# A change to a kernel

A Trainium2 kernel in raw Bass. Each change is traced through the code before it is run; then its result is given, and at the end why.

## The inputs

From the reference program:

~~~python
D_MODEL = 1024
BATCH = 1
SEQ = 512
DEPTH = 2
N_MEM = 256
D_FF = 2816
EPS = 1e-6
ROPE_THETA = 10000.0
GLA_HEADS = 4
GLA_DK = 64
GLA_DV = 128
GLA_RANK = 16
GLA_TAU = 16.0
GLA_CHUNK = 64
GLA_WIDTH = GLA_HEADS * GLA_DV
S5_GROUP = 16
S5_WIDTH = D_MODEL - GLA_WIDTH
S5_GROUPS = S5_WIDTH // S5_GROUP
S5_STATE = 64
S5_DT_MIN = 0.001
S5_DT_MAX = 0.1
ATT_HEADS = 8
ATT_KV_HEADS = 2
ATT_HEAD_DIM = D_MODEL // ATT_HEADS
IDX_HEADS = 8
IDX_DIM = 64
TOPK_MAX = 256
Q_BLOCK = 128
XA_HEADS = 4
XA_HEAD_DIM = D_MODEL // XA_HEADS
N_EVEN = (DEPTH + 1) // 2
N_ODD = DEPTH // 2
EV_SIZES = (GLA_HEADS * GLA_DK, GLA_HEADS * GLA_DK, GLA_WIDTH, GLA_WIDTH, GLA_RANK, S5_WIDTH)
OD_SIZES = (ATT_HEADS * ATT_HEAD_DIM, ATT_KV_HEADS * ATT_HEAD_DIM, ATT_KV_HEADS * ATT_HEAD_DIM,
            IDX_HEADS * IDX_DIM, IDX_DIM, IDX_HEADS)
EV_IN = sum(EV_SIZES)
OD_IN = sum(OD_SIZES)
kernel_name = "hybrid_gla_s5_dsa_macaron_memxattn"
~~~

The reference program's inputs, by name, type and shape:

~~~text
x: float32 [1, 512, 1024]
mem: float32 [1, 256, 1024]
positions: int32 [1, 512]
ffn1_norm: float32 [2, 1024]
ffn1_w_gate: float32 [2, 1024, 2816]
ffn1_w_up: float32 [2, 1024, 2816]
ffn1_w_down: float32 [2, 2816, 1024]
mix_norm: float32 [2, 1024]
ev_w_in: float32 [1, 1024, 2064]
ev_w_out: float32 [1, 1024, 1024]
gla_w_alpha: float32 [1, 16, 256]
gla_b_alpha: float32 [1, 256]
gla_norm: float32 [1, 128]
s5_lambda_re: float32 [1, 32, 64]
s5_lambda_im: float32 [1, 32, 64]
s5_log_dt: float32 [1, 32]
s5_B_re: float32 [1, 32, 64, 16]
s5_B_im: float32 [1, 32, 64, 16]
s5_C_re: float32 [1, 32, 16, 64]
s5_C_im: float32 [1, 32, 16, 64]
s5_D: float32 [1, 32, 16]
s5_w_glu: float32 [1, 512, 512]
s5_b_glu: float32 [1, 512]
od_w_in: float32 [1, 1024, 2120]
od_w_out: float32 [1, 1024, 1024]
xa_norm: float32 [2, 1024]
mem_norm: float32 [1024]
xa_wq: float32 [2, 1024, 1024]
xa_wk: float32 [2, 1024, 1024]
xa_wv: float32 [2, 1024, 1024]
xa_wo: float32 [2, 1024, 1024]
ffn2_norm: float32 [2, 1024]
ffn2_w_gate: float32 [2, 1024, 2816]
ffn2_w_up: float32 [2, 1024, 2816]
ffn2_w_down: float32 [2, 2816, 1024]
final_norm: float32 [1024]
~~~

## The kernel

This version passes the check below. Parts that the changes do not touch are left out, as marked.

~~~python
from contextlib import ExitStack
import numpy as np
import concourse.bass as bass
from concourse import mybir
F32 = mybir.dt.float32
F32R = mybir.dt.float32r
I32 = mybir.dt.int32
ALU = mybir.AluOpType
ACT = mybir.ActivationFunctionType
AX = mybir.AxisListType
P = 128
T = 512
# ... lines 13 to 16 left out
FC = FF // P
EPS = 1e-6
BLK = 1024
# ... lines 20 to 56 left out
def od_bank(u):
    return [1, 0][u] if u < 2 else BANKS[u % 4 - 2]
# ... lines 59 to 61 left out
XQ_AT = [109, 299]
LONE = XQ_AT[0] - 1
OD_AT, OD_TILES = 257, 15
OD_V_KS = [range(0, 3), range(3, 6), range(6, 8)]
N_BLOCKS = 381
BANKS = [2, 4, 3, 5]
DOWN_BANKS = [0, 2, 4, 3, 5, 6, 7, 1]
DOWN_FIRST = [5, 6, 7, 0, 1, 2, 3, 4]
DOWN_FIRST_SEVEN = [5, 6, 0, 1, 2, 7, 3, 4]
SSQ_BANK = 0
MEAN_BANK, Y_BANKS = 3, (1, 7)
Y_POOL = (6, 7)
RCOL_BANK = [6, 7]
GLU_BANKS = [0, 1, 0, 1]
OUT_CHUNKS = [(1, k) for k in range(4, 8)] + [(0, k) for k in range(4)]
EV_V_BANKS = [2, 3, 0, 4]
GO_BANKS = [2, 4, 6, 7]
def kv_bank(l, t):
    if l:
        return 1
    return [5, 3][t % 2] if t < 8 else [5, 6, 7, 6][(t - 8) // 2]
KV_FREE_0 = {8: ("kv_out", 7), 10: ("gla_o", 3), 12: ("gla_o", 4), 14: ("kv_out", 10)}
def kv_free(l, t):
    if l and t == 0:
        return ("idx_acc", len(LOGITS))
    if l:
        return ("kv_out", 12 + t if t < 8 else 20 + (t - 8) // 2) if t < 8 or t % 2 == 0 else None
    return ("kv_out", t - 1) if 2 <= t < 8 else KV_FREE_0.get(t)
TAP_BANKS = [1, 0, 1]
WARM = 11
# ... lines 92 to 102 stand in the diff
HALF_T = T // 2
XQ_BASE, OD_BASE = [13, 36], 21
PAIRS = FFN_AT + XQ_AT + [EV_AT, OD_AT]
_SPLITS = [("n0", 8), ("h0", FC), ("n1", 8), ("y", 4), ("glu", 4), ("gla", 4), ("n2", 8), ("xa0", 8),
           ("n3", 8), ("h1", FC), ("n4", 8), ("h2", FC), ("n5", 8), ("att", 8), ("n6", 8), ("xa1", 8),
           ("n7", 8), ("h3", FC)]
BEFORE = {name: sum(n for _, n in _SPLITS[:i]) for i, (name, _) in enumerate(_SPLITS)}
X_LO_NORM = [BEFORE[f"n{i}"] for i in range(8)]
X_LO_HID = [BEFORE[f"h{i}"] for i in range(4)]
X_LO_GLA, X_LO_Y, X_LO_GLU, X_LO_ATT = (BEFORE[i] for i in ("gla", "y", "glu", "att"))
X_LO_XA = [BEFORE["xa0"], BEFORE["xa1"]]
OD_ORDER = [14, 10, 11, 12, 13] + list(range(10))
LOGITS = [(qb, hd + e) for qb, hd in ((3, 0), (2, 0), (3, 2), (2, 2), (3, 4), (2, 4), (3, 6), (2, 6),
                                      (1, 0), (1, 2), (1, 4), (1, 6)) for e in range(2)]
LOGIT_TILES = range(3, 9)
LOGIT_CHUNKS = (1, 5)
WI = IDX_HEADS
UNITS = [(g, qb) for qb in (0, 3, 2, 1) for g in range(2)]
FILL_BEHIND = (0, 1, 2, 3, 6)
UNIT_TR = [sum(qb + 1 for _, qb in UNITS[:i + 1]) for i in range(len(UNITS))]
V_GAIN = 0
V_MEMG = 72
V_GLAN = 80
V_BALPHA = 81
V_D = 83
V_BGLU = 87
V_LRE, V_LIM, V_LDT = 91, 107, 123
# ... lines 130 to 163 left out
def seven_of(f, p):
    return SEVEN_BEFORE[f] + p - SEVEN[f]
def seven_at(f):
    return sorted(SEVEN).index(f)
def is_seven(b):
    return any(FFN_AT[f] + 2 * at <= b < FFN_AT[f] + 2 * FC for f, at in SEVEN.items())
def sevens_before(b):
    return sum(is_seven(x) for x in range(b))
def build_trunk(nc, xT, memT, pos, vecs, w_alpha, s5b, s5bt, s5c, blocks, mats, mask, rows, stream, out):
    with ExitStack() as ctx:
# ... lines 174 to 215 left out
        def area(at, n=T):
# ... lines 217 to 231 left out
        def split_p(hd, mc, part):
            return X[hd // 2][:, 4 + 2 * (hd % 2) + mc, part, :]
        def split_v(hd, part):
            chunk = X[0][:, 2 + hd, part, :] if hd < 2 else X[1][:, hd - 2, part, :]
# ... lines 236 to 249 left out
        def unit(f, name, part):
            return WU[:, seven_units(f)[name][part], :]
        def weight_sum(name):
            return t3[:] if name == "T3" else ps[:, SUM_BANKS[name], :]
        def gate_up(p):
            g, u = (ps[:, BANKS[2 * (p % 2) + e], :] for e in range(2))
# ... lines 256 to 263 left out
        def held(f, name, part):
            at = SEVEN_HELD[name]
            return X[1 - NORM_TO[FFN_NORM[f]]][:, at:at + 2, part, :].rearrange("p a (e t) -> p a e t", e=2)
        def held_chunk(f, name, part, k):
            e = k % 2
            return X[1 - NORM_TO[FFN_NORM[f]]][:, SEVEN_HELD[name] + k // 2, part, e * HALF_T:(e + 1) * HALF_T]
        block = ctx.enter_context(nc.Block())
        @block.sync
        def _(sp):
            def load(b, s, half):
                c = slice(half * HALF, (half + 1) * HALF)
                src = stream[b] if isinstance(b, int) else stream[bass.ds(b, 1)].rearrange("a p n -> p (a n)")
# ... lines 276 to 296 left out
            def plain(first, end):
                n = (end - first) // 2
                with sp.Fori(0, n) as i:
# ... lines 300 to 305 left out
            def seven(f, p):
                g, u, n = FFN_AT[f] + 2 * p, FFN_AT[f] + 2 * p + 1, 3 * (seven_of(f, p) - 1)
                again = p > SEVEN[f]
# ... lines 309 to 325 left out
            for f in sorted(SEVEN):
                plain(first, FFN_AT[f] + 2 * SEVEN[f])
                for p in range(SEVEN[f], FC + 1):
# ... lines 329 to 335 left out
        def _(pool):
# ... lines 337 to 372 left out
            def seven_prepare(f, p):
# ... lines 374 to 382 left out
                if (f, p) == (2, SEVEN[2]):
# ... lines 384 to 393 left out
            while b < N_BLOCKS:
                if is_seven(b):
                    f = max(g for g in SEVEN if FFN_AT[g] < b)
                    for p in range(SEVEN[f], FC):
                        if p - 2 >= SEVEN[f]:
# ... lines 399 to 411 left out
        def _(pe):
# ... lines 413 to 456 left out
            def tile(b, t, x, free=None, beside=None):
                slot, bank = t
                pe.wait_ge(S("half_split"), b + 1)
                if free is not None:
                    pe.wait_ge(*free)
                for k in range(KC):
                    if k == KC // 2:
                        m.then_inc(S("half_done"), 1)
                        pe.wait_ge(split_ready, b + 1)
                    if beside is not None:
                        beside(k)
                    m = tile_k(bank, slot, x, k, k == 0, k == KC - 1)
                m.then_inc(S("block_done"), 1)
            def project(n, at, nt, x, free_sem, free_base, per, waits0, waits1, between=None, beside=None):
# ... lines 471 to 474 left out
                for k in range(KC):
                    if k == KC // 2 and n:
                        pe.wait_ge(split_ready, at + 2)
                    if n == 0 and k == 0:
                        pe.wait_ge(S("x_hi"), 1)
                        for t in range(2):
# ... lines 481 to 483 left out
                            for s in range(2):
                                pe.matmul(ps[:, BANKS[t], :], W[:, t, s, 0:P], X[x][:, 0, 0, :],
                                          start=(s == 0), stop=False)
                        pe.wait_ge(S("x_lo"), 1)
                        for t in range(2):
                            pe.matmul(ps[:, BANKS[t], :], W[:, t, 0, 0:P], X[x][:, 0, 1, :], start=False, stop=False)
                        continue
                    pe.wait_ge(S("x_lo"), X_LO_NORM[n] + k + 1)
                    for t in range(min(2, nt)):
# ... lines 493 to 496 left out
                        m = tile_k(BANKS[t], (at + t) % 2, x, k, k == 0, k == KC - 1)
# ... lines 498 to 500 left out
                            m.then_inc(S("block_done"), 1)
                if beside is not None:
                    beside(0)
                for s, v in waits1:
                    pe.wait_ge(s, v)
                for t in (2, 3):
                    mean_at = (2, 7) if n == 0 else (2, 4)
                    tile(at + t, ((at + t) % 2, BANKS[t]), x,
                         beside=lambda k: mean_square(n) if (t, k) == mean_at else
                         memory_norm(1) if (n, t, k) == (4, 2, 6) else None)
                    if beside is not None:
                        beside(t - 1)
                full, first = (nt - 4) // 4, 1
                if per == 2 and nt <= 8:
                    for t in range(4, nt):
                        tile(at + t, ((at + t) % 2, BANKS[t % 4]), x,
                             (S("up_ready") if t % 2 else S("gate_ready"), free_base + t // 2 - 1))
                    return
                if between is not None:
                    for t in range(4, 8):
                        free = [(S("gate_ready"), free_base + 1), (S("up_ready"), free_base + 1),
                                (free_sem, free_base + 2), (free_sem, free_base + 2)][t - 4]
                        tile(at + t, ((at + t) % 2, BANKS[t % 4]), x, free)
                    between()
                    first = 2
                if full >= first:
                    with pe.Fori(first, 1 + full) as i:
                        for t in range(4):
                            need = (i * 2 + (t // 2 - 1) if per == 2 else i * 4 + (t - 3)) + free_base
                            tile(i * 4 + (at + t), ((at + t) % 2, BANKS[t]), x, (free_sem, need))
                for t in range(4 + 4 * full, nt):
                    tile(at + t, ((at + t) % 2, BANKS[t % 4]), x, (free_sem, free_base + t - 3))
            def ffn(f):
                n, at = FFN_NORM[f], FFN_AT[f]
                x, xo = NORM_TO[n], 1 - NORM_TO[n]
                w0 = [(S("h_ready"), 8 * (n - 1) + (3 if f == 2 else 6))] if n else []
                w1 = [(S("h_ready"), 8 * n)] if n else []
                project(n, at, 2 * SEVEN.get(f, FC), x, S("hid_done"), FC * f, 2, w0, w1,
                        (lambda: memory_norm(0)) if f == 0 else None)
                if f in SEVEN:
                    for p in range(SEVEN[f], FC):
                        seven(f, p)
                dn = at + 2 * FC
                order = DOWN_FIRST_SEVEN if f in SEVEN else DOWN_FIRST
                def down_k(slot, d4, b, nn, start, stop):
                    at = order.index(nn) if start else nn
                    c = slice(at * P, (at + 1) * P)
                    ch = [6, 7, 4, 5][d4]
                    return mm3(ps[:, DOWN_BANKS[nn], :], W[:, slot, 0, c], W[:, slot, 1, c],
                               X[xo][:, ch, 0, :], X[xo][:, ch, 1, :], start, stop)
                def down(b, slot, d4, lo, first):
                    pe.wait_ge(S("half_split"), b + 1)
                    pe.wait_ge(S("x_lo"), lo)
                    for i, nn in enumerate(order if first else range(8)):
                        if i == 4:
                            m.then_inc(S("half_done"), 1)
                            pe.wait_ge(split_ready, b + 1)
                        if first and nn == 0:
                            pe.wait_ge(S("std_ready"), n + 1)
                        if first and nn == 1 and f not in SEVEN:
                            pe.wait_ge(S("hid_done"), FC * (f + 1))
                        if first and nn == 1 and f in SEVEN:
                            pe.wait_ge(S("gate_ready"), FC * (f + 1) - 1)
                        if first and nn == 7 and f in SEVEN:
# ... lines 565 to 568 left out
                for d in range(4):
                    down(dn + d, (dn + d) % 2, d, lo0 + d + 1, d == 0)
                with pe.Fori(1, 5) as i:
                    for s in range(4):
                        down(i * 4 + (dn + s), (dn + s) % 2, s, i * 4 + (lo0 + s + 1), False)
                pe.wait_ge(S("half_split"), dn + FC)
                pe.wait_ge(S("x_lo"), lo0 + FC)
                for nn in range(8):
                    if nn == 4:
                        pe.wait_ge(split_ready, dn + FC)
                    m = down_k((dn + 20) % 2, 0, 0, nn, False, False)
# ... lines 580 to 583 left out
                    m = down_k((dn + 21) % 2, 1, 0, nn, False, True)
                    m.then_inc(S("down_out") if nn < 7 else S("block_done"), 1)
            def seven(f, p):
# ... lines 587 to 589 left out
                first = p == SEVEN[f]
                def tokens(i, j):
                    t = slice((i - 1) * HALF_T, i * HALF_T)
                    return lambda k, part: X[x][:, 4 * (j - 1) + k, part, t]
                def summed(name):
                    return lambda k, part: held_chunk(f, name, part, k)
                def product(dst, name, moving, start=False, stop=False):
                    for k in range(4):
                        c = slice(k * P, (k + 1) * P)
                        wh, wl = (unit(f, name, part)[:, c] for part in range(2))
# ... lines 600 to 633 left out
            def out_proj(o, chunks, lo, n_prev_free, beside=None):
# ... lines 635 to 637 left out
                for t in range(8):
# ... lines 639 to 644 left out
                    for k in range(KC):
# ... lines 646 to 652 left out
                        m = mm3(ps[:, BANKS[t % 4], :], W[:, b % 2, 0, c], W[:, b % 2, 1, c],
# ... lines 654 to 693 left out
            def values(at, q, width, banks, between=None):
                per = BLK // width
                b = at + q
                pe.wait_ge(S("half_split"), b + 1)
                for kk in range(per):
                    if kk == per // 2:
# ... lines 700 to 703 left out
                    k = q * per + kk
# ... lines 705 to 725 left out
            def gla():
                def state_step(c):
# ... lines 728 to 733 left out
                    for p in range(2):
                        for e in range(2):
                            m = pe.matmul(ps[64 * e:64 * e + 64, BANKS[c % 2], p * P:(p + 1) * P],
# ... lines 737 to 890 left out
            def od_values():
                for q, ks in enumerate(OD_V_KS):
                    b = OD_AT + q
                    pe.wait_ge(S("half_split"), b + 1)
                    for kk, k in enumerate(ks):
# ... lines 896 to 900 left out
                        for tt in range(4):
# ... lines 902 to 904 left out
                            m = mm3(ps[:, BANKS[tt], 0:2 * P + WI], X[1][:, k, 0, tc], X[1][:, k, 1, tc],
# ... lines 906 to 986 left out
            def cross(l, n, waits0, waits1):
                base, at = XQ_BASE[l], XQ_AT[l]
                def scores(hd):
                    pe.wait_ge(S("proj_out"), base + 2 * hd + 2)
# ... lines 991 to 1001 left out
                def turn(hd):
# ... lines 1003 to 1006 left out
                    for mc in range(2):
                        for qb in range(QB):
                            m = pe.transpose(ps[:, BANKS[2 + mc], qb * P:(qb + 1) * P],
# ... lines 1010 to 1032 left out
                project(n, at, 4, 1, S("proj_out"), base, 1, waits0, waits1)
                def query(t):
                    if t >= 6:
                        pe.wait_ge(S("xa_tl"), 8 * l + t - 5)
                    tile(at + t, ((at + t) % 2, BANKS[t % 4]), 1, (S("proj_out"), base + t - 3))
# ... lines 1038 to 1046 left out
                pe.wait_ge(S("proj_out"), base + 8)
# ... lines 1048 to 1099 left out
            ffn(0)
# ... lines 1101 to 1108 left out
            ffn(1)
            ffn(2)
# ... lines 1111 to 1121 left out
            ffn(3)
# ... lines 1123 to 1125 left out
        def _(act):
# ... lines 1127 to 1143 left out
            def norm(n, between=None):
# ... lines 1145 to 1165 left out
                for k in range(KC if n else 0):
# ... lines 1167 to 1184 left out
                    if n in FFN_NORM and FFN_NORM.index(n) in SEVEN:
# ... lines 1186 to 1191 left out
                if n and n in FFN_NORM and FFN_NORM.index(n) in SEVEN:
# ... lines 1193 to 1213 left out
            def ffn(f, beside=None, behind=None):
# ... lines 1215 to 1218 left out
                def table(q):
                    sl = q % 2
                    m, c, sn = kv[:, 4 * sl * T:(4 * sl + 1) * T], kv[:, (4 * sl + 2) * T:(4 * sl + 3) * T], \
                        kv[:, (4 * sl + 3) * T:(4 * sl + 4) * T]
                    act.wait_ge(S("s5_turn"), q + 1)
                    if q >= 2:
                        act.wait_ge(S(f"tab_out{sl}"), 16)
                    chain(act.activation(sn, m, ACT.Sin, scale=TWO_PI_BELOW))
                    chain(act.activation(m, m, ACT.Abs))
                    chain(act.activation(c, m, ACT.Sin, scale=-TWO_PI_BELOW, bias=epsc[:, 1:2]))
                    act.dma_start(s5_tables[q], kv[:, (4 * sl + 2) * T:(4 * sl + 4) * T]).then_inc(S(f"tab_out{sl}"), 16)
# ... lines 1230 to 1232 left out
                    act.dma_start(area(A_BRAW, 2 * T), s5bt.rearrange("p c j o -> p (c j o)")).then_inc(S("b_raw"), 16)
                seven(f, silu, table)
                dn = at + 2 * FC
                def part(d, d4, used):
                    if used is not None:
                        act.wait_ge(S("block_done"), used)
                    ch = [6, 7, 4, 5][d4]
                    act.activation(X[xo][:, ch:ch + 1, 0, :], hid[:, d, :], ACT.Copy).then_inc(S("x_hi"), 1)
                if f in SEVEN:
                    act.wait_ge(S("m_done"), 3 * SEVEN_BEFORE[f + 1])
                for d in range(4):
                    act.wait_ge(S("hid_done"), FC * f + d + 1)
                    part(slice(d, d + 1), d, None)
                for s in range(1 if f in SEVEN else 0, 2):
                    silu(last, s)
                act.wait_ge(S("hid_done"), FC * (f + 1))
                if beside is not None:
                    beside()
                if f == 1:
                    for d in range(4, 20):
                        part(slice(d, d + 1), d % 4, dn + d - 3)
                        if d in TABLES_BEHIND:
                            tables(TABLES_BEHIND.index(d))
                        if d == TABLES_BEHIND[0]:
                            act.dma_start(area(A_MEM, 4 * T).rearrange("p (k m) -> p k m", m=MEM), memT
                                          ).then_inc(S("mem_in1"), 16)
                        if d == SQUARES_BEHIND:
# ... lines 1260 to 1268 stand in the diff
                    behind()
            def sums_high(f, names):
                for name in names:
                    i = 4 * seven_at(f) + ["S1", "S2", "S4", "S3"].index(name)
                    act.wait_ge(S("s_sum"), i + 1)
                    if name in ("S4", "S3"):
                        act.wait_ge(S("ssq_done"), FFN_NORM[f] + 1)
                    act.activation(held(f, name, 0), token_sum.rearrange("p (a e) t -> p a e t", e=2), ACT.Copy
                                   ).then_inc(S("s_hi"), 1)
            def seven(f, silu, table):
                at = SEVEN[f]
                def aside(p):
                    if f == 0 and p == 1:
                        memory_squares(0)
                    if f == 0 and p == 3:
# ... lines 1284 to 1291 stand in the diff
                        act.wait_ge(*raw_sem(f, p, name))
                        src = raw_of(f, name)
                    else:
                        if name == "T3":
                            act.wait_ge(S("w_sum3"), q + 1)
                        else:
                            act.wait_ge(S("w_sum"), 3 * q + ("T1", "T2", "T4").index(name) + 1)
                        src = weight_sum(name)
                    if name in ("B11", "T1", "T2"):
                        if p > at:
                            act.wait_ge(S("m_done"), 3 * (q - 1) + ("B11", "T1", "T2").index(name) + 1)
                    else:
                        act.wait_ge(S("half_done") if name in ("B22", "B21") else S("block_done"),
                                    b - 1 if name in ("B22", "T3") else b)
                    act.activation(unit(f, name, 0), src, ACT.Copy).then_inc(S("u_hi"), 1)
                def keep(p, name):
                    q, i = seven_of(f, p), ("c1", "c5", "c2").index(name)
                    c11, c21, c12, c22 = gate_up(p)
                    act.wait_ge(S("m_done"), 3 * q + i + 1)
                    before = 3 * (q - 1) + {"c2": 1, "c5": 2, "c1": 0}[name]
                    if before > 0:
                        act.wait_ge(S("m_joined"), before)
                    act.activation(kept(p, name), c12 if name == "c5" else c21, ACT.Copy).then_inc(S("m_kept"), 1)
                def third_sum():
                    act.wait_ge(S("s_lo"), 4 * seven_at(f) + 3)
                    act.activation(token_sum, quarter_of(1, 1), ACT.Copy).then_inc(S("gained"), 1)
                    sums_high(f, ("S3",))
                if f == 2:
                    memory(1)
# ... lines 1321 to 1359 left out
            def memory(l):
                act.wait_ge(S("mssq_done"), l + 1)
                act.wait_ge(S("rstd_ready"), [1, 5][l])
                act.activation((t3 if l else std)[:, 0:MEM], ps[:, 1, 0:MEM], ACT.Sqrt, bias=epsc[:, 0:1]
                               ).then_inc(S("mstd"), 1)
            def memory_split(l):
                m = area(A_MEM, 4 * T).rearrange("p (k m) -> p k m", m=MEM)
                act.wait_ge(S("mem_n"), 8 * l + 8)
                act.wait_ge(S("block_done"), FFN_AT[2 * l] + 2 * FC)
                for k in range(KC):
                    act.activation(memX[:, k, 0, :], m[:, k, :], ACT.Copy).then_inc(S("mem_hi"), 1)
# ... lines 1371 to 1536 left out
            def odd_inputs():
# ... lines 1538 to 1542 left out
                for u in range(OD_TILES):
# ... lines 1544 to 1549 left out
                    if u == 0:
                        act.wait_ge(S("rcol_ready"), 2)
                        for tt in range(4):
                            act.wait_ge(S("wi_ready"), tt + 1)
                            act.activation(od_val[:, tt, :], ps[:, BANKS[tt], 0:2 * P],
# ... lines 1555 to 1604 left out
            def cross(l):
# ... lines 1606 to 1614 left out
                def copies(hd):
                    for mc in range(2):
                        act.wait_ge(S("xa_tr"), 8 * l + 2 * hd + mc + 1)
                        act.activation(split_p(hd, mc, 0), ps[:, BANKS[2 + mc], :], ACT.Copy).then_inc(S("xa_t"), 1)
# ... lines 1619 to 1638 left out
                exps(3)
                upper(1)
                copies(3)
                upper(2)
                upper(3)
            kv_next = [0]
            def fill(l, n):
                for _ in range(n):
                    if kv_next[0] < 16:
                        kv_out(l, kv_next[0])
                        kv_next[0] += 1
            def piece(b, q):
                c = quarter(0, q)
                act.dma_start(raw[:, b, c], stream[b][:, c]).then_inc(S(f"raw{b}a") if q else S(f"piece{b}a"), 16)
            piece(0, 0)
            act.dma_start(vec[:], vecs).then_inc(S("vec_in"), 16)
            piece(0, 1)
            piece(1, 1)
            norm(0)
            ffn(0, lambda: memory_split(0), s5_begin)
            norm(1)
            s5_weights()
            s5()
            gla()
            norm(2, lambda k: kv_out(0, 9 + k) if k in (2, 4, 6) else None)
            cross(0)
            norm(3)
# ... lines 1666 to 1672 stand in the diff
            attention(lambda n: fill(1, n))
            norm(6)
            cross(1)
            norm(7)
            ffn(3)
            norm(8)
            for k in range(KC - len(Y_POOL)):
                act.wait_ge(S("y_ready"), k + 1)
                act.dma_start(out[:, k, :], h[:, k, :]).then_inc(S("out_done"), 16)
            act.wait_ge(S("out_done"), 16 * KC)
        @block.vector
        def _(dve):
            step = [0]
            def chain(ins):
                step[0] += 1
                ins.then_inc(S("dve_step"), 1)
                dve.wait_ge(S("dve_step"), step[0])
            def lo_of(dst, src, hi_ap, count):
                dve.wait_ge(S("x_hi"), count)
                dve.tensor_tensor(dst, src, hi_ap.bitcast(F32), ALU.subtract).then_inc(S("x_lo"), 1)
            def norm(n, factor, mm_sem, mm_base, banks):
                to = NORM_TO[n] if n < 8 else None
                def lower(k):
                    if to is None:
                        return
                    dve.wait_ge(S("x_hi"), X_LO_NORM[n] + k + 1)
                    dve.scalar_tensor_tensor(X[to][:, k, 1, :], h[:, k, :], gain(n, k),
# ... lines 1700 to 1750 left out
                if n and n in FFN_NORM and FFN_NORM.index(n) in SEVEN:
# ... lines 1752 to 1780 left out
            def norm_after_out(n, o):
                norm(n, 1.0, None, (None, o), [BANKS[t % 4] for t in range(8)])
            def ffn(f, beside=None, behind=None):
                at, xo = FFN_AT[f], 1 - NORM_TO[FFN_NORM[f]]
                def gate(i, s):
                    dve.wait_ge(S("block_done"), i * 4 + (at + 2 * s + 1))
                    dve.tensor_tensor(tg[:, s, :], ps[:, BANKS[2 * s], :], rstd[:], ALU.mult
                                      ).then_inc(S("gate_ready"), 1)
                    dve.wait_ge(S("block_done"), i * 4 + (at + 2 * s + 2))
                    dve.tensor_tensor(tu[:, s, :], ps[:, BANKS[2 * s + 1], :], rstd[:], ALU.mult
# ... lines 1791 to 1794 left out
                    dst = hid[:, j:j + 1, :] if isinstance(i, int) else hid[:, bass.ds(j, 1), :]
                    dve.tensor_tensor(dst, sg[:, s:s + 1, :], tu[:, s:s + 1, :], ALU.mult
                                      ).then_inc(S("hid_done"), 1)
                def part(d, d4, count):
                    ch = [6, 7, 4, 5][d4]
                    dve.wait_ge(S("x_hi"), count)
                    dve.tensor_tensor(X[xo][:, ch:ch + 1, 1, :], hid[:, d, :],
                                      X[xo][:, ch:ch + 1, 0, :].bitcast(F32), ALU.subtract
                                      ).then_inc(S("x_lo"), 1)
                def low_part(d):
                    part(slice(d, d + 1), d % 4, X_LO_HID[f] + d + 1)
                last = FC // 2 - 1
                seven(f, gate, low_part)
                base = X_LO_HID[f]
                if f not in SEVEN:
                    dve.wait_ge(S("hid_done"), FC * f + 4)
                    for d in range(4):
                        low_part(d)
                    for s in range(2):
                        gate(last, s)
                dve.wait_ge(S("hid_done"), FC * (f + 1))
                if beside is not None:
                    beside()
                if f == 0:
                    steps = s5_all_weights()
                    for d in range(4, 20):
                        part(slice(d, d + 1), d % 4, base + d + 1)
                        if 5 <= d < 19:
                            next(steps)
                elif f == 1:
                    for d in range(4, 20):
                        low_part(d)
                        if d in TABLES_BEHIND:
                            tables(TABLES_BEHIND.index(d))
# ... lines 1829 to 1837 stand in the diff
                    behind()
            def seven(f, gate, low_part):
                at = SEVEN[f]
                def add(p, name):
                    q = seven_of(f, p)
                    b11, b12, b21, b22 = (raw_of(f, x) for x in ("B11", "B12", "B21", "B22"))
                    if name == "T1":
                        dve.wait_ge(*raw_sem(f, p, "B11"))
                        dve.wait_ge(*raw_sem(f, p, "B12"))
                        if p == at:
                            dve.wait_ge(S("s_lo"), 4 * seven_at(f) + 4)
                        else:
                            dve.wait_ge(S("u_lo"), 3 * q - 2)
                        ins = dve.tensor_tensor(weight_sum("T1"), b12, b11, ALU.subtract)
                    elif name == "T2":
                        dve.wait_ge(*raw_sem(f, p, "B22"))
                        dve.wait_ge(S("w_sum"), 3 * q + 1)
                        dve.wait_ge(S("u_hi"), 7 * q + 2)
                        ins = dve.tensor_tensor(weight_sum("T2"), b22, weight_sum("T1"), ALU.subtract)
                    else:
                        dve.wait_ge(*raw_sem(f, p, "B21"))
                        dve.wait_ge(S("w_sum"), 3 * q + 2)
                        dve.wait_ge(S("u_hi"), 7 * q + 3)
                        ins = dve.tensor_tensor(weight_sum("T4"), b21, weight_sum("T2"), ALU.subtract)
                    ins.then_inc(S("w_sum"), 1)
                def low(p, name):
                    dve.wait_ge(S("u_hi"), 7 * seven_of(f, p) + {"T1": 2, "T2": 3, "T4": 7}[name])
                    dve.tensor_tensor(unit(f, name, 1), weight_sum(name), unit(f, name, 0).bitcast(F32), ALU.subtract
# ... lines 1866 to 1880 left out
                def up_out(p):
# ... lines 1882 to 1884 left out
                    dve.tensor_tensor(tu[:, s, :], ps[:, BANKS[2 * s + 1], :], rstd[:], ALU.mult
                                      ).then_inc(S("up_ready"), 1)
                def gate_out(p):
                    s = p % 2
                    dve.wait_ge(S("m_joined"), 3 * seven_of(f, p) + 3)
                    dve.tensor_tensor(tg[:, s, :], ps[:, BANKS[2 * s], :], rstd[:], ALU.mult
                                      ).then_inc(S("gate_ready"), 1)
                parts = s5_constants()
                def aside(p):
                    if f == 0 and p == 1:
                        memory_sum(0)
                    if f == 0 and p in CONSTANTS_AT:
                        next(parts)
                    if f == 0 and p == 4:
                        memory_root(0)
                        memory(0)
                    if f == 0 and TABLES_AT <= p < TABLES_AT + 4:
                        turns(p - TABLES_AT)
# ... lines 1903 to 1920 left out
                add(at, "T2")
                low(at, "T1")
                add(at, "T4")
                low(at, "T2")
                gate((at - 1) // 2, (at - 1) % 2)
                for p in range(at, FC):
                    more = p + 1 < FC
                    if p > at:
                        join(p - 1, "C11")
                        gate_out(p - 1)
                    low(p, "T4")
                    if more:
                        add(p + 1, "T1")
                    if p == at:
                        join(p, "C12")
                        add(p + 1, "T2")
                        join(p, "C22")
                        low(p + 1, "T1")
                    else:
                        if more:
                            add(p + 1, "T2")
                        join(p, "C12")
                        if more:
                            low(p + 1, "T1")
                        join(p, "C22")
                    if more:
                        add(p + 1, "T4")
# ... lines 1948 to 1953 stand in the diff
                        low_part(1)
                join(FC - 1, "C11")
                last, s = FC - 1, (FC - 1) % 2
                gate_out(last)
                dve.wait_ge(S("up_ready"), FC * (f + 1))
                dve.wait_ge(S("silu"), FC * (f + 1))
                dve.tensor_tensor(hid[:, last, :], sg[:, s, :], tu[:, s, :], ALU.mult).then_inc(S("hid_done"), 1)
                low_part(2)
                low_part(3)
            def ev_out(t):
                dve.wait_ge(S("block_done"), EV_AT + t + 1)
                if t < 4:
                    dve.tensor_tensor(by_offset(Pt[t]), ps[:, BANKS[t], :].rearrange("p (k s) -> p k s", s=STRIDE),
                                      rstd[:].rearrange("p (k s) -> p k s", s=STRIDE), ALU.mult
                                      ).then_inc(S("proj_out"), 1)
                else:
                    r = slice(0, 2 * RANK if t == 4 else P)
                    dve.tensor_tensor(Pt[t][r, :], ps[r, EV_BANKS[(t - 4) % 3], :], rstd[r, :], ALU.mult
                                      ).then_inc(S("proj_out"), 1)
            def tile_out(at, t):
                dve.wait_ge(S("block_done"), at + t + 1)
                dve.tensor_tensor(Pt[t], ps[:, BANKS[t % 4], :], rstd[:], ALU.mult).then_inc(S("proj_out"), 1)
            def rstd_columns(l):
                dve.wait_ge(S("rcol_mm"), l + 1)
                dve.tensor_copy(col[:, 16:20], ps[:, RCOL_BANK[l], :].rearrange("p (t n) -> p t n", n=P)[:, :, 0]
                                ).then_inc(S("rcol_ready"), 1)
                dve.wait_ge(S("rcol_ready"), l + 1)
# ... lines 1981 to 1994 left out
            def memory(l):
                m = area(A_MEM, 4 * T).rearrange("p (k m) -> p k m", m=MEM)
                for k in range(KC):
                    g = vec[:, V_MEMG + k:V_MEMG + k + 1]
                    dve.scalar_tensor_tensor(m[:, k, :], m[:, k, :], g, std[:, MEM:T], ALU.mult, ALU.mult
                                             ).then_inc(S("mem_n"), 1)
                dve.wait_ge(S("mem_n"), 8 * l + 8)
            def memory_split(l):
                m = area(A_MEM, 4 * T).rearrange("p (k m) -> p k m", m=MEM)
                for k in range(KC):
                    dve.wait_ge(S("mem_hi"), 8 * l + k + 1)
                    dve.tensor_tensor(memX[:, k, 1, :], m[:, k, :], memX[:, k, 0, :].bitcast(F32), ALU.subtract
                                      ).then_inc(S("mem_lo"), 1)
# ... lines 2008 to 2024 left out
            def s5_constants():
# ... lines 2026 to 2032 left out
                yield
                chain(dve.tensor_tensor(th, lr, dt, ALU.mult))
                exact_exp(mag, th)
                yield
# ... lines 2037 to 2042 left out
                chain(dve.tensor_tensor(pl, th, ph, ALU.subtract))
                yield
                dve.wait_ge(S("th_trig"), 2)
                chain(dve.tensor_tensor(l_r, tn(7), mag, ALU.mult))
                chain(dve.tensor_tensor(l_i, tn(8), mag, ALU.mult))
                chain(dve.tensor_copy(ab_i, l_i))
                chain(dve.tensor_scalar(ab_r, l_r, 1.0, None, ALU.subtract))
                den, t1 = tn(5), tn(6)
                chain(dve.tensor_tensor(den, lr, lr, ALU.mult))
                chain(dve.tensor_tensor(t1, li, li, ALU.mult))
                chain(dve.tensor_tensor(den, den, t1, ALU.add))
                chain(dve.reciprocal(den, den))
                chain(dve.tensor_tensor(fr, ab_r, lr, ALU.mult))
                chain(dve.tensor_tensor(t1, ab_i, li, ALU.mult))
                chain(dve.tensor_tensor(fr, fr, t1, ALU.add))
                chain(dve.tensor_tensor(fr, fr, den, ALU.mult))
                chain(dve.tensor_tensor(fi, ab_i, lr, ALU.mult))
                chain(dve.tensor_tensor(t1, ab_r, li, ALU.mult))
                chain(dve.tensor_tensor(fi, fi, t1, ALU.subtract))
                chain(dve.tensor_tensor(fi, fi, den, ALU.mult))
                yield
                chain(dve.tensor_tensor(mag, mag, mag, ALU.mult))
                chain(dve.tensor_tensor(mag, mag, mag, ALU.mult))
                def times(dst, x, y):
                    xr, xi, yr, yi = powers[:, x, :], powers[:, x + 1, :], powers[:, y, :], powers[:, y + 1, :]
                    chain(dve.tensor_tensor(tn(3), xi, yi, ALU.mult))
                    chain(dve.tensor_tensor(powers[:, dst, :], xr, yr, ALU.mult))
                    chain(dve.tensor_tensor(powers[:, dst, :], powers[:, dst, :], tn(3), ALU.subtract))
# ... lines 2071 to 2081 stand in the diff
                for c in (TWO_PI_1, TWO_PI_2, TWO_PI_3):
                    chain(dve.scalar_tensor_tensor(x, k, -c, x, ALU.mult, ALU.add))
            def turns(q):
                if q == 0:
                    dve.wait_ge(S("time_in"), 16)
                time = area(A_TIME).rearrange("p (j k) -> p j k", j=4)
                ph = sc5[:, C_PH + 4 * q:C_PH + 4 * q + 4].unsqueeze(2).to_broadcast([P, 4, NK])
                pl = sc5[:, C_PL + 4 * q:C_PL + 4 * q + 4].unsqueeze(2).to_broadcast([P, 4, NK])
                a, b = (kv[:, (4 * (q % 2) + i) * T:(4 * (q % 2) + i + 1) * T].rearrange("p (j k) -> p j k", j=4)
                        for i in range(2))
                chain(dve.tensor_tensor(a, time, ph, ALU.mult))
                chain(dve.tensor_scalar(b, a, MAGIC, MAGIC, ALU.add, ALU.subtract))
                chain(dve.tensor_tensor(a, a, b, ALU.subtract))
                chain(dve.tensor_tensor(b, time, pl, ALU.mult))
                chain(dve.tensor_tensor(a, a, b, ALU.add))
                chain(dve.tensor_scalar(b, a, MAGIC, MAGIC, ALU.add, ALU.subtract))
                dve.tensor_tensor(a, a, b, ALU.subtract).then_inc(S("s5_turn"), 1)
            def by_group(x):
                return x.rearrange("p (j o) -> p j o", j=16)
            def power(at):
                return (powers[:, at + c, :].unsqueeze(2).to_broadcast([P, 16, 32]) for c in range(2))
            def s5_all_weights():
                for m in range(STRIDE):
                    yield from s5_output_weights(m)
                for i in range(STRIDE - 1):
                    yield from s5_input_weights(i)
            def s5_output_weights(m):
                if m == 0:
# ... lines 2110 to 2121 left out
                yield
# ... lines 2123 to 2125 left out
                yield
            def s5_input_weights(i):
# ... lines 2128 to 2137 left out
                yield
# ... lines 2139 to 2141 left out
                yield
# ... lines 2143 to 2170 left out
            def gla():
                def state_step(c):
# ... lines 2173 to 2175 left out
                    for p in range(2):
                        src = ps[:, BANKS[c % 2], p * P:(p + 1) * P]
# ... lines 2178 to 2322 left out
            def indexer_weights():
                for tt in range(4):
                    dve.tensor_scalar(col[:, 32 + 8 * tt:40 + 8 * tt], ps[:, BANKS[tt], 2 * P:2 * P + WI],
# ... lines 2326 to 2420 left out
            def cross(l):
                at, base = XQ_AT[l], 0
# ... lines 2423 to 2441 left out
                def weights_lower(hd):
                    for mc in range(2):
                        dve.wait_ge(S("xa_t"), 8 * l + 2 * hd + mc + 1)
                        dve.tensor_tensor(split_p(hd, mc, 1), ps[:, BANKS[2 + mc], :], split_p(hd, mc, 0).bitcast(F32),
# ... lines 2446 to 2474 left out
                lower(2)
                lower(3)
            dve.memset(ones[:], 1.0 / D).then_inc(S("ones_set"), 1)
            dve.wait_ge(S("ones_set"), 1)
            dve.tensor_copy(ones_r[:], ones[:]).then_inc(S("ones_set"), 1)
            dve.memset(epsc[:, 0:1], EPS).then_inc(S("eps_set"), 1)
            dve.memset(epsc[:, 1:2], float(np.pi / 2)).then_inc(S("eps_set"), 1)
            norm(0, 1.0, None, (0,), None)
            ffn(0, lambda: memory_split(0))
            norm_after_ffn(1, 0)
            for t in range(4):
                ev_out(t)
            dve.wait_ge(S("blocks_in"), 16)
            s5_tap(0)
            s5_tap(1)
            s5_tap(2)
            rstd_columns(0)
            ev_out(4)
            s5()
            gla_sums()
            s5_out(3)
            s5_lower(2)
            gla_decay()
            s5_lower(3)
            gla()
            norm_after_out(2, 0)
            cross(0)
# ... lines 2502 to 2508 stand in the diff
            norm_after_out(6, 2)
            cross(1)
            norm_after_out(7, 3)
            ffn(3)
            norm_after_ffn(8, 3)
            dve.wait_ge(S("rstd_rows"), 1)
            for k in range(KC - len(Y_POOL)):
                dve.scalar_tensor_tensor(h[:, k, :], h[:, k, :], gain(8, k), ps[:, Y_BANKS[0], :], ALU.mult, ALU.mult
                                         ).then_inc(S("y_ready"), 1)
def wide(w):
    k, n = w.shape
    return w.reshape(k // P, P, n // P, P).transpose(2, 1, 0, 3)
def rows_of(w, per):
    k, n = w.shape
    return w.reshape(k // P // per, per, P, n).transpose(0, 2, 1, 3)
def lay_out(inp):
    f = np.float32
    a = {k: np.asarray(v) for k, v in inp.items()}
    def chunks(m):
        return np.ascontiguousarray(m.T.reshape(KC, P, -1).transpose(1, 0, 2))
    def cols(v):
        return v.reshape(-1, P).T
    def pad(w):
        return np.concatenate([w, np.zeros((w.shape[0], P - w.shape[1]), f)], axis=1)
    blocks = []
    def add(b):
        blocks.append(b.reshape(b.shape[0], P, BLK))
    def ffn(name, l):
        gate, up = wide(a[f"{name}_w_gate"][l]), wide(a[f"{name}_w_up"][l])
        add(np.stack([gate, up], axis=1).reshape(2 * FC, P, KC, P))
        down = rows_of(a[f"{name}_w_down"][l], 1).reshape(FC, P, 8, P)
        down[0] = down[0][:, DOWN_FIRST_SEVEN if 2 * l + (name == "ffn2") in SEVEN else DOWN_FIRST]
        add(down)
    def memory(l):
        wv = a["xa_wv"][l]
        return list(wide(a["xa_wk"][l])) + [
            b for quarter in range(4) for b in rows_of(wv[:, quarter * MEM:(quarter + 1) * MEM], 4)]
    ev, od = a["ev_w_in"][0], a["od_w_in"][0]
    q, k, v, r, al, u = np.split(ev, np.cumsum([256, 256, 512, 512, 16]), axis=1)
    ffn("ffn1", 0)
# ... lines 2549 to 2552 left out
    region = {f"{kind}{t}": b for kind, each in (("k", memory(0)), ("g", glu), ("o", outs)) for t, b in enumerate(each)}
# ... lines 2554 to 2557 left out
    ffn("ffn2", 0)
    ffn("ffn1", 1)
# ... lines 2560 to 2563 left out
        for kk, at in zip(ks, (0, 2 * P + WI, 4 * P + 2 * WI) if b < 2 else (0, HALF)):
# ... lines 2565 to 2567 left out
    for b in memory(1):
# ... lines 2569 to 2572 left out
    ffn("ffn2", 1)
# ... lines 2574 to 2620 left out
~~~

## The check

Each version is built for the chip and then run in the instruction-level simulator with its race detector on. The run must end, and the outputs must be finite and agree with the reference within bounds. A version can fail by a data race, a semaphore race, a deadlock, NaN or inf, wrong values, a read of memory that it has not written, or a refusal by the build. The simulator fills memory that was never written with NaN and refuses most reads of bytes that still belong to an earlier tile.

## Change 1, to the kernel above

~~~diff
--- before.py
+++ after.py
@@ -92,11 +92,12 @@
 X_PIECES = [0, 1, 2, 3, 4, 6]
 NORM_TO = [0, 1, 1, 1, 0, 1, 1, 1]
 FFN_NORM = [0, 3, 4, 7]
-CONSTANTS_AT, TABLES_AT = [2, 3, 5, 6, 7], 8
+CONSTANTS_AT, TABLES_AT = [2, 3, 5, 6], 7
 OUT_NORM = [2, 3, 6, 7]
-SEVEN = {0: 14, 1: 3, 2: 4, 3: 3}
+SEVEN = {0: 13, 1: 3, 2: 4, 3: 3}
 TABLES_BEHIND, SQUARES_BEHIND = (8, 13), 17
 SEVEN_BEFORE = {f: sum(FC - at for g, at in SEVEN.items() if g < f) for f in range(5)}
+POWERS_AT = range(SEVEN[0] + 1, SEVEN[0] + 7)
 SUMS_AT = {1: "S2", 5: "S4", 6: "S3"}
 SUM_BANKS = {"T1": 6, "T2": 7, "T4": 0}
 SECOND_BANK = 1
@@ -1260,9 +1261,14 @@
                             memory_squares(1)
                     act.wait_ge(S("msq_added"), 16)
                 else:
-                    with act.Fori(1, 5) as i:
+                    with act.Fori(1, 3 if f == 2 else 5) as i:
                         for s in range(4):
                             part(bass.ds(i * 4 + s, 1), s, i * 4 + (dn + s - 3))
+                    if f == 2:
+                        memory_split(1)
+                        with act.Fori(3, 5) as i:
+                            for s in range(4):
+                                part(bass.ds(i * 4 + s, 1), s, i * 4 + (dn + s - 3))
                 for d in (20, 21):
                     part(slice(d, d + 1), d % 4, dn + d - 3)
                 if behind is not None:
@@ -1284,8 +1290,8 @@
                         memory(0)
                     if f == 0 and p == CONSTANTS_AT[2] + 1:
                         s5_constants()
-                    if f == 0 and TABLES_AT <= p < TABLES_AT + 4:
-                        table(p - TABLES_AT)
+                    if f == 0 and TABLES_AT < p <= TABLES_AT + 4:
+                        table(p - TABLES_AT - 1)
                 def high(p, name):
                     q, b = seven_of(f, p), FFN_AT[f] + 2 * p
                     if name in ("B11", "B22", "B21"):
@@ -1666,7 +1672,7 @@
             act.dma_start(area(A_POS + T).bitcast(I32), pos.to_broadcast([P, T])).then_inc(S("pos_in"), 16)
             ffn(1)
             norm(4)
-            ffn(2, lambda: memory_split(1))
+            ffn(2)
             norm(5)
             odd_inputs()
             kv_next[0] = 0
@@ -1829,9 +1835,14 @@
                         if d == SQUARES_BEHIND:
                             memory_sum(1)
                 else:
-                    with dve.Fori(1, 5) as i:
+                    with dve.Fori(1, 3 if f == 2 else 5) as i:
                         for s in range(4):
                             part(bass.ds(i * 4 + s, 1), s, i * 4 + (base + s + 1))
+                    if f == 2:
+                        memory_split(1)
+                        with dve.Fori(3, 5) as i:
+                            for s in range(4):
+                                part(bass.ds(i * 4 + s, 1), s, i * 4 + (base + s + 1))
                 for d in (20, 21):
                     part(slice(d, d + 1), d % 4, base + d + 1)
                 if behind is not None:
@@ -1948,6 +1959,8 @@
                     up_out(p)
                     if more:
                         low(p + 1, "T2")
+                    if f == 0 and p in POWERS_AT:
+                        next(parts)
                     if not more:
                         dve.wait_ge(S("hid_done"), FC * f + 4)
                         low_part(0)
@@ -2071,11 +2084,14 @@
                     chain(dve.tensor_tensor(tn(3), xi, yr, ALU.mult))
                     chain(dve.tensor_tensor(powers[:, dst + 1, :], xr, yi, ALU.mult))
                     chain(dve.tensor_tensor(powers[:, dst + 1, :], powers[:, dst + 1, :], tn(3), ALU.add))
+                yield
                 times(L_POW + 2, L_POW, L_POW)
+                yield
                 times(L_POW + 4, L_POW + 2, L_POW)
+                yield
                 for m in range(1, STRIDE):
                     times(G_POW + 2 * m, G_POW, L_POW + 2 * (m - 1))
-                yield
+                    yield
             def reduce_angle(x, k):
                 chain(dve.tensor_scalar(k, x, 0.15915494309189535, MAGIC, ALU.mult, ALU.add))
                 chain(dve.tensor_scalar(k, k, MAGIC, None, ALU.subtract))
@@ -2502,7 +2518,7 @@
             norm_after_out(3, 1)
             ffn(1)
             norm_after_ffn(4, 1)
-            ffn(2, lambda: (memory(1), memory_split(1)))
+            ffn(2, lambda: memory(1))
             norm_after_ffn(5, 2)
             odd_inputs()
             attention()
~~~

### Trace

1. The hunks in order.
 - Constants: `CONSTANTS_AT` loses its fifth entry, `TABLES_AT` goes 8 to 7, `SEVEN[0]` goes 14 to 13, and `POWERS_AT = range(14, 20)` is new. Through `SEVEN` this alters the PE tile count, the sync and Pool loops, `SEVEN_BEFORE`, and the thresholds on `u_hi`, `m_done`, `w_sum` and others.
 - Act `ffn`: for f = 2 the `Fori(1, 5)` is split at 3 with `memory_split(1)` between (memX, `mem_hi`, `mem_n`, X[xo], `x_hi`).
 - Act aside: `table(q)` now runs for p = 8..11, with q = p - 8 as before.
 - Act main: `ffn(2)` drops its beside.
 - DVE `ffn`: the same split (`mem_lo`, `x_lo`).
 - DVE seven: `next(parts)` for p in `POWERS_AT`.
 - `s5_constants`: more yields among the `times` calls (powers, tn(3)).
 - DVE main: beside for f = 2 is only `memory(1)`.

2. Do the generator steps add up? The printed yields before the last section are four, and the old trailing yield made five for five entries of `CONSTANTS_AT`. In the new version the fifth `next` runs the two squarings of `mag` and stops at the yield before the first `times`. Then come a yield after L_POW+2, one after L_POW+4, and one per m in `range(1, STRIDE)`. The source `L_POW + 2 * (m - 1)` has three slots written (L_POW, +2, +4), which suggests STRIDE = 4 and m = 1, 2, 3. The total is 4 + 1 + 2 + 3 = 10. The nexts are 4 at p = 2, 3, 5, 6 and 6 at p = 14..19, also 10. With `for p in range(at, FC)` and at = 13, all of 14..19 are visited. Every power is then written before `steps = s5_all_weights()`, which follows the seven part on the same DVE program, and each write goes through `chain`. Whether tn(3) shares bytes with something used between p = 7 and p = 19 is in omitted lines.

3. Do the tables still find their inputs? DVE `turns(0)` moves to p = 7. It reads C_PH and C_PL; `pl` is finished by the third `next` at p = 5. The fourth, at p = 6, waits `th_trig` 2, which Act's `s5_constants()` should serve at p == CONSTANTS_AT[2] + 1 = 6, as before. Act `table(0)` at p = 8 waits `s5_turn` 1, given at p = 7. `turns(2)` at p = 9 rewrites the kv slot of table 0; its printed body has no wait on `tab_out0`. The old order had `turns(2)` at p = 10 with `table(0)` at p = 8. Now DVE at p = 9 has only the ordering of the pair pipeline behind it: Act `table(0)` reads at p = 8 and issues a DMA out of slots 2 and 3, while `turns` writes slots 0 and 1. The activation reads and writes m (slot 0) in p = 8's aside, and DVE at p = 9 is one pair later instead of two. The placement of `aside` relative to the silu waits is omitted, so this stays open.

4. What does `SEVEN[0] = 13` do on PE? `ffn(0)` calls `project(n, at, 2 * SEVEN.get(f, FC), x, S("hid_done"), FC * f, 2, ...)`, so nt = 26, per = 2, free_base = 0. The short branch needs `nt <= 8`; 26 does not take it. `full = (nt - 4) // 4` = 22 // 4 = 5. `between` is set for f = 0, so tiles 4..7 are done one by one and `first = 2`.

5. The loop `pe.Fori(first, 1 + full)` runs i = 2..5. Trip i = 2: t = 0, 1 need 4 + (0 - 1) = 3, and t = 2, 3 need 4. Tiles 8..11 belong to pairs 4 and 5, so they await pairs 2 and 3 out of their banks: right. Middle trip i = 3: needs 5 and 6, tiles 12..15. Last trip i = 5: needs 9, 9, 10, 10, tiles 20..23, pairs 10 and 11. These are in pair units, as `hid_done` counts.

6. The tail is `for t in range(4 + 4 * full, nt)`, that is range(24, 26). Formerly nt = 28 gave full = 6 and range(28, 28), empty, so this loop never ran with per = 2 for f = 0. Now it runs t = 24 and t = 25 with `(free_sem, free_base + t - 3)`. That is `hid_done` >= 21 for t = 24 and >= 22 for t = 25. The formula is for per = 1. The other FFNs have nt = 6, 8 and 6, and all leave by the `nt <= 8` branch, so they never meet it.

7. Can `hid_done` reach 21 while PE stands there? `tile` does `pe.wait_ge(*free)` before its matmuls, so tile 24's `block_done` is not given. `hid_done` is incremented once per pair in `gate`, and after that by the seven part. `gate(i, s)` for pair 12 is `gate((at - 1) // 2, (at - 1) % 2)` = gate(6, 0), waiting `block_done` at 24 + at + 1, which is tile 24 itself. Pairs 0..11 give at most 12. The remaining increments need the seven products, which PE issues only after `project` returns (`if f in SEVEN: for p in range(SEVEN[f], FC): seven(f, p)`). Hence the count stays at 12 or below against a threshold of 21. `hid_done` starts at zero in the first FFN, so no earlier count helps. The printed increments on this name are all in DVE `ffn` and `seven`; no other printed engine adds to it.

8. Does any other printed line bypass that wait? `free is not None` is true for the tail, and `tile` has no special case. Sync's `plain(first, FFN_AT[f] + 2 * SEVEN[f])` only loads; it does not release PE. The cycle is therefore PE waiting for `hid_done` 21, and DVE waiting for PE's tile 24. Act's silu for pair 12 and Pool's splits run out behind them.

9. The moved `memory_split(1)`, briefly. Act waits `mem_n` 16, given by DVE `memory(1)` in its beside ahead of the part loop, and `block_done` at FFN_AT[2] + 2 * FC = dn. The preceding parts reach a threshold of dn + 8, above that. DVE waits `mem_hi` after its own eight parts, while Act needs nothing from those beyond PE progress through `x_lo`. PE needs parts up to d = 11 from both engines, and both have issued them before the split, so no ring forms here. The split loops cover i = 1, 2 and 3, 4, all of d = 4..19. Act's operands are SBUF to SBUF, which ScalarE may access.

10. Weighing: the certain fault is the PE wait in the tail of `project` in the very first FFN. It does not depend on schedule, and no output can be completed behind it. The possible issue with one pair less between `turns` and `table` (step 3) is not shown by the printed lines; if real it could precede this point, at p = 9, but it is only a possibility. Register and space matters are unchanged. The forecast is that the run stops in ffn(0) with PE waiting for `hid_done` 21, a deadlock.

Verdict before the run: it deadlocks (chance of passing: 3 in 100).

### Result

The version deadlocked.

~~~text
DeadlockException: Deadlock detected!
simulate(): machine quiescent with 48 timeline(s) still parked — deadlock:
  core 0 I-114: parked on SemWait { wait: SyncWait { sync_type: semaphore, id: 112, ant_name: Some("half_split"), wait_mode: sem_ge_imm, wait_value: Some(28), wait_reg: None }, receive_overhead_ns: 0 }
  core 0 I-1293: parked on SemWait { wait: SyncWait { sync_type: semaphore, id: 126, ant_name: Some("u_hi"), wait_mode: sem_ge_imm, wait_value: Some(4), wait_reg: None }, receive_overhead_ns: 35 }
  core 0 I-17431: parked on SemWait { wait: SyncWait { sync_type: semaphore, id: 124, ant_name: Some("half_done"), wait_mode: sem_ge_imm, wait_value: Some(25), wait_reg: None }, receive_overhead_ns: 8 }
  core 0 I-21242: parked on SemWait { wait: SyncWait { sync_type: semaphore, id: 125, ant_name: Some("block_done"), wait_mode: sem_ge_imm, wait_value: Some(25), wait_reg: None }, receive_overhead_ns: 7 }
[cut]
~~~

## Trying a fix

Steps 6 and 7 found it: `block_done` 25 fits DVE's `gate(6, 0)`, awaiting tile 24; PE's `hid_done` wait falls in the cut part. The tail of `project` must count pairs when `per == 2`: 11 for tiles 24 and 25, as its loop does. `SEVEN[0] = 13` stays.

~~~diff
--- before.py
+++ after.py
@@ -531,5 +531,6 @@
                             tile(i * 4 + (at + t), ((at + t) % 2, BANKS[t]), x, (free_sem, need))
                 for t in range(4 + 4 * full, nt):
-                    tile(at + t, ((at + t) % 2, BANKS[t % 4]), x, (free_sem, free_base + t - 3))
+                    need = t // 2 - 1 if per == 2 else t - 3
+                    tile(at + t, ((at + t) % 2, BANKS[t % 4]), x, (free_sem, free_base + need))
             def ffn(f):
                 n, at = FFN_NORM[f], FFN_AT[f]
~~~

Tiles 24 and 25 now wait for `hid_done` 11, given after pair 10 has left their banks; its tiles 20 and 21 are already issued, so the ring opens. Tails with `per` 1 keep their counts. What the deadlock may hide is the odd start at pair 13, the powers written during the seven part, and the moved `memory_split(1)`. Odd starts already work for f = 1 and 3, so passing is more likely than not. Chance of passing: 77 in 100.

The patched version passed the check.

The check ends cleanly, so the wait of `project`'s tail was the only fault that the check meets, and the risks the forecast named did not show. The patched version was not run on a chip. The patch cures the fault: tiles 24 and 25 still wait for pair 10, which held their banks. It gives up no part of the change; the moved tables, the spread powers and the split part loop were tested only together.

## Why change 1 failed

The rule comes from the code: a threshold must use the unit its semaphore counts in, and `hid_done` counts pairs. Before the change, nt = 28 left the tail as range(28, 28), empty, and that alone kept its per-tile count from `ffn(0)`. A chip would hang as well (not run); the Trainium skill's page on debugging hangs lists unsatisfiable semaphore waits as a cause.

The trace in hindsight. The forecast was right. Step 6 decided it, with step 7 showing that `hid_done` stays at 12 or below while tile 24 waits; both hold. Step 2 rested on a guess of STRIDE = 4. Step 3 left open `turns(2)` at p = 9 beside `table(0)` at p = 8, because the placement of `aside` is left out. The patched version keeps both, and the moved `memory_split(1)`, so the check finds no fault there; the ordering on a chip is not settled by that.

To carry over. When a constant sets a tile count, recompute each loop's trip count and look at any tail that was empty before: its wait must count in the same unit (pairs or tiles) as the semaphore it names.
